# A change to a kernel

A Trainium2 kernel in Tile for eight cores. Each change is traced through the code before it is run; then its result is given, and at the end why.

## The inputs

From the reference program:

~~~python
D_MODEL = 1024
BATCH = 1
SEQ = 1024
DEPTH = 1
CHUNK = 64
Q_BLOCK = 128
SB_HEADS = 8
SB_HEAD_DIM = 64
SB_WIDTH = SB_HEADS * SB_HEAD_DIM
HG_HEADS = 4
HG_HEAD_DIM = 128
HG_WIDTH = HG_HEADS * HG_HEAD_DIM
N_BRANCH = 2
D_FF = 4 * D_MODEL
IN_COLS = 3 * SB_WIDTH + 4 * HG_WIDTH + N_BRANCH * D_MODEL
EPS = 1e-6
kernel_name = "hybrid_stickbreak_hgrn2_gated_merge"
_drawn_inputs = setup_float32
def setup_float32(seed: int = 0) -> dict:
    key = jax.random.key(0)
    ks = jax.random.split(key, 14)
    f32 = jnp.float32
    def nrm(k, shape, fan_in):
        return jax.random.normal(k, shape, f32) * (fan_in ** -0.5)
    return {
        "x": jax.random.normal(ks[0], (BATCH, SEQ, D_MODEL), f32),
        "norm1_g": 1.0 + 0.05 * jax.random.normal(ks[1], (DEPTH, D_MODEL), f32),
        "w_in": nrm(ks[2], (DEPTH, D_MODEL, IN_COLS), D_MODEL),
        "b_gate": 0.05 * jax.random.normal(ks[3], (DEPTH, N_BRANCH * D_MODEL), f32),
        "lb_logits": 0.5 * jax.random.normal(ks[4], (DEPTH + 1, HG_WIDTH), f32),
        "hg_norm_g": 1.0 + 0.05 * jax.random.normal(ks[5], (DEPTH, HG_WIDTH), f32),
        "w_o_sb": nrm(ks[6], (DEPTH, SB_WIDTH, D_MODEL), SB_WIDTH),
        "w_o_hg": nrm(ks[7], (DEPTH, HG_WIDTH, D_MODEL), HG_WIDTH),
        "w_out": nrm(ks[8], (DEPTH, D_MODEL, D_MODEL), D_MODEL),
        "norm2_g": 1.0 + 0.05 * jax.random.normal(ks[9], (DEPTH, D_MODEL), f32),
        "w_ff1": nrm(ks[10], (DEPTH, D_MODEL, D_FF), D_MODEL),
        "w_ff2": nrm(ks[11], (DEPTH, D_FF, D_MODEL), D_FF),
        "final_g": 1.0 + 0.05 * jax.random.normal(ks[12], (D_MODEL,), f32),
    }
def setup_float32(seed=0):
    import zlib
    import numpy as np
    out = dict(_drawn_inputs(seed))
    spreads = {}
    factors = {'b_gate': 6.422, 'lb_logits': 2.921, 'hg_norm_g': 3.533}
    for name, (base, spread) in spreads.items():
        noise = np.random.default_rng([zlib.crc32(name.encode()), seed]).standard_normal(out[name].shape)
        drawn = base * np.exp(spread * noise) if base else spread * noise
        out[name] = __import__('jax').numpy.asarray(drawn.astype(out[name].dtype))
    for name, factor in factors.items():
        out[name] = (out[name] * factor).astype(out[name].dtype)
    return out
def setup_inputs():
    return {k: jnp.asarray(v).astype(jnp.bfloat16) for k, v in setup_float32(0).items()}
~~~

## The kernel

This version passes the check below.

~~~python
from concourse import mybir
import concourse.bass as bass
from concourse.masks import make_identity, make_upper_triangular, make_lower_triangular
BF = mybir.dt.bfloat16
F = mybir.dt.float32
AF = mybir.ActivationFunctionType
ALU = mybir.AluOpType
EPS = 1e-6
GROUPS = [list(range(8))]
NEG = -30000.0
CLAMP = 80.0
BIG = 1.0e30
def input_shard_spec():
    return {"x": (None, ("core_a", "core_b", "hbm"), None)}
def kernel(tc, ins, outs):
    nc = tc.nc
    out = outs[0]
    x = ins["x"]
    w_in = ins["w_in"][0]
    pid = nc.partition_id()
    half = pid % 2
    hp = (pid // 2) * 2
    hd = pid // 2
    def sync_dep(later, earlier):
        tc.add_manual_dep(later.ins, earlier.ins.name, mybir.DependencyInfo(mybir.DependencyClass.Sync, mybir.DependencyReason.DATA), reason="pace")
    def order_dep(later, earlier):
        tc.add_manual_dep(later.ins, earlier.ins.name, mybir.DependencyInfo(mybir.DependencyClass.NoSync, mybir.DependencyReason.DATA), reason="order")
    import contextlib
    es = contextlib.ExitStack()
    per = es.enter_context(tc.sbuf_pool(name="per", bufs=1))
    psum = es.enter_context(tc.psum_pool(name="psum", bufs=1))
    def mm_bank(dt=F, n=512):
        return psum.tile([128, n], dt, tag="mm", bufs=2, name="mmb")
    def z_bank():
        return psum.tile([128, 512], F, tag="z", bufs=4, name="zb")
    W1 = per.tile([128, 8, 4096], BF, tag="W1", name="W1")
    WOS = per.tile([128, 4, 1024], BF, tag="WOS", name="WOS")
    WOH = per.tile([128, 4, 1024], BF, tag="WOH", name="WOH")
    WOUT = per.tile([128, 8, 1024], BF, name="WOUT")
    ident = per.tile([128, 128], BF, name="ident")
    identf = per.tile([128, 128], F, name="identf")
    ones = per.tile([128, 128], BF, name="ones")
    prmT = per.tile([128, 32], F, name="prmT")
    xT = per.tile([128, 8, 128], BF, name="xT")
    fgb = per.tile([128, 1024], BF, name="fgb")
    gT_all = per.tile([128, 2, 8, 128], BF, name="gT_all")
    oR = per.tile([128, 2, 4, 128], BF, name="oR")
    epst = per.tile([128, 1], F, name="epst")
    ph1 = tc.sbuf_pool(name="ph1", bufs=1)
    p1 = ph1.__enter__()
    apool = tc.sbuf_pool(name="att", bufs=1)
    ap = apool.__enter__()
    earlyA = tc.sbuf_pool(name="earlyA", bufs=1, side="right")
    pa = earlyA.__enter__()
    earlyB = tc.sbuf_pool(name="earlyB", bufs=1, side="right")
    pe = earlyB.__enter__()
    xnT = pa.tile([128, 8, 8, 128], BF, name="xnT")
    orecv = per.tile([128, 2, 8, 128], BF, name="orecv")
    st_all = per.tile([128, 8, 128], BF, name="st_all")
    ccm = tc.collective(replica_groups=GROUPS, shared_outs=[xnT[:], gT_all[:], orecv[:], st_all[:]], sems=6)
    cc = ccm.__enter__()
    nc.scalar.preload_act_table_set("natural_log_exp_and_others")
    xo = pa.tile([128, 1024], BF, name="xo")
    nc.sync.dma_start(out=xo[:], in_=x[0])
    prm = pa.tile([16, 128], BF, name="prm")
    nc.scalar.dma_start(out=prm[0:8, :], in_=ins["norm1_g"][0].rearrange("(a b) -> a b", b=128))
    nc.scalar.dma_start(out=prm[8:16, :], in_=ins["norm2_g"][0].rearrange("(a b) -> a b", b=128))
    wv3 = w_in.rearrange("(c p) f -> p c f", p=128)
    whi = pa.tile([128, 8, 128], BF, name="whi")
    wh = [pe.tile([128, 8, 128], BF, name="wh%d" % n) for n in range(3)] + [whi]
    wsb = pa.tile([128, 8, 192], BF, name="wsb")
    wg = pa.tile([128, 8, 2, 128], BF, name="wg")
    def load_wh(n):
        off = (1536, 2560, 3072, 2048)[n]
        return nc.sync.dma_start(out=wh[n][:], in_=wv3[:, :, bass.ds(hd * 128 + off, 128)])
    def load_sb(n):
        return nc.sync.dma_start(out=wsb[:, :, n * 64:(n + 1) * 64], in_=wv3[:, :, bass.ds(pid * 64 + n * 512, 64)])
    load_sb(0)
    load_sb(1)
    load_wh(0)
    load_sb(2)
    make_identity(nc, ident[:])
    make_identity(nc, identf[:])
    nc.vector.memset(ones[:], 1.0)
    nc.vector.memset(epst[:], EPS)
    pp = mm_bank(BF, 1024)
    nc.tensor.transpose(pp[:, 0:16], prm[:], ident[0:16, 0:16])
    nc.vector.tensor_copy(prmT[:, 0:16], pp[:, 0:16])
    g1T = prmT[:, 0:8]
    g2T = prmT[:, 8:16]
    xnm = pa.tile([128, 8, 128], BF, name="xnm")
    ss = p1.tile([128, 1], F, name="ss")
    nc.scalar.activation(xnm[:].rearrange("p c f -> p (c f)"), xo[:], AF.Square, accum_out=ss[:])
    rs = p1.tile([128, 1], F, name="rs")
    nc.scalar.activation(rs[:], ss[:], AF.Ln, scale=1.0 / 1024, bias=epst[:])
    nc.scalar.activation(rs[:], rs[:], AF.Exp, scale=-0.5)
    xn = pa.tile([128, 1024], BF, name="xn")
    nc.vector.tensor_scalar(xn[:], xo[:], rs[:], None, op0=ALU.mult)
    pt = mm_bank(BF, 1024)
    for c in range(8):
        nc.tensor.transpose(pt[:, c * 128:(c + 1) * 128], xn[:, c * 128:(c + 1) * 128], ident[:])
    for q in range(2):
        cs = slice(q * 4, q * 4 + 4)
        ev = nc.vector.tensor_tensor(xnm[:, cs, :], pt[:].rearrange("p (c f) -> p c f", f=128)[:, cs, :],
                                g1T[:, cs].unsqueeze(2).to_broadcast([128, 4, 128]), op=ALU.mult)
        inc = cc.remote_dma_broadcast_einops(xnT[:, cs, :, :], xnm[:, cs, :], remote_sem=cc.sems[q], repeat="R p c f -> S p c R f")
    loads = [load_wh(1), load_wh(2), load_wh(3)]
    sync_dep(loads[0], ev)
    for n in range(2):
        loads.append(nc.sync.dma_start(out=wg[:, :, n, :], in_=wv3[:, :, bass.ds(pid * 128 + 3584 + n * 1024, 128)]))
    prm2 = pa.tile([8, 128], BF, name="prm2")
    nc.vector.memset(prm2[:], 0.0)
    nc.gpsimd.dma_start(out=prm2[0:2, :], in_=ins["lb_logits"][:, bass.ds(hd * 128, 128)])
    nc.gpsimd.dma_start(out=prm2[2:4, :], in_=ins["b_gate"][0].rearrange("(a b) -> a b", b=1024)[:, bass.ds(pid * 128, 128)])
    nc.gpsimd.dma_start(out=prm2[4:5, :], in_=ins["hg_norm_g"][0:1, bass.ds(hd * 128, 128)])
    pp = mm_bank(BF, 1024)
    nc.tensor.transpose(pp[:, 0:8], prm2[:], ident[0:8, 0:8])
    nc.vector.tensor_copy(prmT[:, 16:24], pp[:, 0:8])
    lbd = p1.tile([128, 1], F, name="lbd")
    nc.vector.tensor_tensor(lbd[:], prmT[:, 16:17], prmT[:, 17:18], op=ALU.subtract)
    for q in range(2):
        cc.wait_inc(cc.sems[q], inc, acquire=[xnT[:, q * 4:q * 4 + 4, :, :]])
    pt2 = mm_bank(BF, 1024)
    for c in range(8):
        nc.tensor.transpose(pt2[:, c * 128:(c + 1) * 128], xo[:, c * 128:(c + 1) * 128], ident[:])
    nc.scalar.copy(xT[:].rearrange("p c f -> p (c f)"), pt2[:])
    ut = p1.tile([128, 128], BF, name="ut")
    make_upper_triangular(nc, ut[:], val=1.0, diag=False)
    negtri = p1.tile([128, 128], BF, name="negtri")
    make_lower_triangular(nc, negtri[:], val=-1.0, diag=True)
    negm = p1.tile([128, 128], BF, name="negm")
    make_lower_triangular(nc, negm[:], val=NEG, diag=True)
    negones = p1.tile([128, 128], BF, name="negones")
    nc.vector.memset(negones[:], -1.0)
    mb = p1.tile([128, 128], BF, name="mb")
    nc.gpsimd.memset(mb[:], 1.0)
    mb3 = mb[:].rearrange("p (n w) -> p n w", w=8)
    nc.gpsimd.affine_select(out=mb3, in_=mb3, pattern=[[-8, 16], [0, 8]], compare_op=ALU.is_ge, fill=0.0, base=0, channel_multiplier=1)
    nc.gpsimd.affine_select(out=mb3, in_=mb3, pattern=[[8, 16], [1, 8]], compare_op=ALU.is_ge, fill=0.0, base=0, channel_multiplier=-1)
    m8 = p1.tile([128, 128], BF, name="m8")
    nc.gpsimd.memset(m8[:], 0.0)
    m83 = m8[:].rearrange("p (n w) -> p n w", w=16)
    nc.gpsimd.memset(m83[:, :, 8:16], 1.0)
    nc.gpsimd.affine_select(out=m83, in_=m83, pattern=[[-16, 8], [0, 16]], compare_op=ALU.is_ge, fill=0.0, base=0, channel_multiplier=1)
    nc.gpsimd.affine_select(out=m83, in_=m83, pattern=[[16, 8], [0, 16]], compare_op=ALU.is_ge, fill=0.0, base=7, channel_multiplier=-1)
    par = p1.tile([128, 8], F, name="par")
    nc.gpsimd.memset(par[:], 0.0)
    nc.gpsimd.memset(par[:].rearrange("p (a b) -> p a b", b=2)[:, :, 1:2], 1.0)
    flO = p1.tile([128, 1], F, name="flO")
    nc.vector.tensor_copy(flO[:], par[:, bass.ds(pid, 1)])
    flE = p1.tile([128, 1], F, name="flE")
    nc.vector.tensor_scalar(flE[:], flO[:], -1.0, 1.0, op0=ALU.mult, op1=ALU.add)
    def load(dst, src, depth=4):
        d = nc.sync.dma_start(out=dst, in_=src)
        sync_dep(d, loads[-depth])
        loads.append(d)
    def stream(dst, src, piece):
        n = dst.shape[1]
        for a in range(0, n, piece):
            load(dst[:, a:a + piece, :], src[a * 128:(a + piece) * 128, :].rearrange("(a p) f -> p a f", p=128))
    load(fgb[:], ins["final_g"].rearrange("(a b) -> a b", a=1).to_broadcast([128, 1024]))
    stream(WOS, ins["w_o_sb"][0], 1)
    stream(WOH, ins["w_o_hg"][0], 1)
    stream(WOUT, ins["w_out"][0], 1)
    for a in range(8):
        for hh in range(4):
            load(W1[:, a, hh * 1024:(hh + 1) * 1024], ins["w_ff1"][0, a * 128:(a + 1) * 128, hh * 1024:(hh + 1) * 1024])
    xnf = xnT[:].rearrange("p c a f -> p c (a f)")
    QT = p1.tile([128, 1024], BF, name="QT")
    KT = p1.tile([128, 1024], BF, name="KT")
    nc.vector.memset(KT[64:128, :], 0.0)
    def proj_qk(hh):
        b = mm_bank()
        for c in range(8):
            nc.tensor.matmul(b[:], lhsT=wsb[:, c, 0:128], rhs=xnf[:, c, hh * 512:(hh + 1) * 512], start=(c == 0), stop=(c == 7))
        nc.scalar.activation(QT[:, hh * 512:(hh + 1) * 512], b[:], AF.Copy, scale=0.125)
        nc.vector.tensor_copy(KT[0:64, hh * 512:(hh + 1) * 512], b[64:128, :])
    proj_qk(1)
    osend = p1.tile([128, 2, 8, 128], BF, name="osend")
    nc.vector.memset(osend[:, 0], 0.0)
    incs, exps, pres, seq = [], [None], [], [None]
    Sz = [[p1.tile([128, 512], BF, name="Sx%d%d" % (g, j)) for j in range(2)] for g in range(2)]
    for g in range(2):
        for j in range(2):
            nc.vector.memset(Sz[g][j][:], 0.0)
    Ss = [Sz[0][0], Sz[1][0]]
    gsend = p1.tile([128, 2, 8, 128], BF, name="gsend")
    units = [(i, g) for i in range(7, -1, -1) for g in (1, 0) if i < 4 * (g + 1)]
    def pre():
        i, g = units[len(pres)]
        lo = max(0, i * 128 - g * 512)
        r = slice(lo, 512)
        qs = slice(g * 512 + lo, g * 512 + 512)
        z = z_bank()
        nc.tensor.matmul(z[:, r], lhsT=KT[:, i * 128:(i + 1) * 128], rhs=QT[:, qs], start=True, stop=True)
        e = ap.tile([128, 512], F, tag="ze", bufs=2, name="e")
        x_ = nc.scalar.activation(e[:, r], z[:, r], AF.Exp)
        if seq[0] is not None:
            order_dep(x_, seq[0])
        exps[0] = nc.scalar.activation(e[:, r], e[:, r], AF.Ln, bias=1.0)
        sp = ap.tile([128, 512], BF, tag="sp", bufs=4, name="sp")
        nc.vector.scalar_tensor_tensor(sp[:, r], e[:, r], 80.0, z[:, r], op0=ALU.min, op1=ALU.max)
        if i * 128 >= g * 512:
            nc.vector.tensor_tensor(sp[:, lo:lo + 128], sp[:, lo:lo + 128], ut[:], op=ALU.mult)
        pres.append((z, sp))
    for _ in range(4):
        pre()
    first_units = exps[0]
    vp = p1.tile([128, 8, 128], BF, name="vp")
    b = mm_bank()
    for tb in (7, 6, 5, 4, 3, 2, 1, 0):
        for c in range(8):
            nc.tensor.matmul(b[:, tb * 64:(tb + 1) * 64], lhsT=xnT[:, c, tb, :], rhs=wsb[:, c, 128:192], start=(tb == 7 and c == 0), stop=(c == 7), skip_group_check=True)
    b3 = b[:].rearrange("p (a f) -> p a f", f=64)
    nc.vector.tensor_scalar(vp[:, :, 0:64], b3, flE[:], None, op0=ALU.mult)
    nc.vector.tensor_scalar(vp[:, :, 64:128], b3, flO[:], None, op0=ALU.mult)
    xh = pe.tile([128, 8, 4, 128], BF, name="xh")
    for q in range(4):
        cs = slice(q * 2, q * 2 + 2)
        nc.vector.tensor_copy(xh[:, cs, :, :], xnT[:, cs, bass.ds(half * 4, 4), :])
    xhf = xh[:].rearrange("p c a f -> p c (a f)")
    lb = p1.tile([128, 1], F, name="lb")
    omlb = p1.tile([128, 1], F, name="omlb")
    for t_, sc_ in ((lb, -1.0), (omlb, 1.0)):
        nc.scalar.activation(t_[:], lbd[:], AF.Exp, scale=sc_)
        nc.vector.tensor_scalar(t_[:], t_[:], 1.0, None, op0=ALU.add)
        nc.vector.reciprocal(t_[:], t_[:])
    def proj_h(n):
        b = mm_bank()
        for c in range(8):
            nc.tensor.matmul(b[:], lhsT=wh[n][:, c, :], rhs=xhf[:, c, :], start=(c == 0), stop=(c == 7))
        return b
    pf = proj_h(0)
    sgf = pe.tile([128, 512], F, name="sgf")
    order_dep(nc.scalar.activation(sgf[:], pf[:], AF.Sigmoid), first_units)
    sgn = pe.tile([128, 512], BF, name="sgn")
    nc.scalar.activation(sgn[:], pf[:], AF.Sigmoid, scale=-1.0)
    kT = p1.tile([128, 512], BF, name="kT")
    nc.vector.tensor_scalar(kT[:], sgn[:], omlb[:], None, op0=ALU.mult)
    pq = proj_h(1)
    sgq = pe.tile([128, 512], BF, name="sgq")
    nc.scalar.activation(sgq[:], pq[:], AF.Sigmoid)
    qT = p1.tile([128, 512], BF, name="qT")
    nc.vector.tensor_tensor(qT[:], pq[:], sgq[:], op=ALU.mult)
    pg = proj_h(2)
    sgg = pe.tile([128, 512], BF, name="sgg")
    i_ = nc.scalar.activation(sgg[:], pg[:], AF.Sigmoid)
    last_sig = nc.scalar.preload_act_table_set("natural_log_exp_and_others")
    order_dep(last_sig, i_)
    ggT = p1.tile([128, 512], BF, name="ggT")
    nc.vector.scalar_tensor_tensor(ggT[:], pg[:], prmT[:, 20:21], sgg[:], op0=ALU.mult, op1=ALU.mult)
    seq[0] = last_sig
    proj_qk(0)
    iv = p1.tile([128, 4, 128], BF, name="iv")
    b = mm_bank()
    for tb in range(4):
        for c in range(8):
            last_proj = nc.tensor.matmul(b[:, tb * 128:(tb + 1) * 128], lhsT=xh[:, c, tb, :], rhs=whi[:, c, :], start=(tb == 0 and c == 0), stop=(c == 7), skip_group_check=True)
    nc.vector.tensor_copy(iv[:].rearrange("p a f -> p (a f)"), b[:])
    lf = pe.tile([128, 512], F, name="lf")
    i_ = nc.scalar.activation(lf[:], sgf[:], AF.Ln, scale=omlb[:], bias=lb[:])
    order_dep(i_, last_sig)
    Bx = p1.tile([128, 513], F, name="Bx")
    nc.gpsimd.memset(Bx[:, 0:1], 0.0)
    nc.vector.tensor_tensor_scan(Bx[:, 1:513], ones[:, 0:1].to_broadcast([128, 512]), lf[:], 0.0, op0=ALU.mult, op1=ALU.add)
    B = Bx[:, 1:513]
    earlyB.__exit__(None, None, None)
    wk = tc.sbuf_pool(name="wk", bufs=1, reuse_waits="tile")
    wp = wk.__enter__()
    def hgrn():
        sT = p1.tile([128, 4, 128], BF, name="sT")
        def expmul(args, src, name, clamp=None, scale=1.0):
            E = wp.tile([128, 512], BF, tag="E", bufs=3, name="E")
            order_dep(nc.scalar.activation(E[:], args, AF.Exp, scale=scale), last_sig)
            o = wp.tile([128, 512], BF, tag=name, name=name)
            nc.vector.tensor_tensor(o[:], E[:], src[:], op=ALU.mult)
            return o
        Bv = B.rearrange("p (n w) -> p n w", w=128)
        D = wp.tile([128, 512], F, tag="D", bufs=3, name="D")
        nc.gpsimd.tensor_tensor(D[:].rearrange("p (n w) -> p n w", w=128), Bv, Bv[:, :, 127:128].to_broadcast([128, 4, 128]), op=ALU.subtract)
        ki = expmul(D[:], kT, "ki", scale=-1.0)
        D = wp.tile([128, 512], F, tag="D", bufs=3, name="D")
        st = Bx[:, 0:512].rearrange("p (n w) -> p n w", w=128)[:, :, 0:1]
        nc.vector.tensor_tensor(D[:].rearrange("p (n w) -> p n w", w=128), Bv, st.to_broadcast([128, 4, 128]), op=ALU.subtract)
        qi = expmul(D[:], qT, "qi")
        qG = expmul(B, qT, "qG")
        dec = p1.tile([128, 4], F, name="dec")
        order_dep(nc.scalar.activation(dec[:], D[:].rearrange("p (n w) -> p n w", w=128)[:, :, 127], AF.Exp), last_sig)
        yield
        pk = mm_bank(BF, 1024)
        for c in range(4):
            nc.tensor.transpose(pk[:, c * 128:(c + 1) * 128], ki[:, c * 128:(c + 1) * 128], ident[:])
        kd = p1.tile([128, 512], BF, name="kd")
        nc.scalar.copy(kd[:], pk[:, 0:512])
        pkv = mm_bank()
        for c in range(4):
            nc.tensor.matmul(pkv[:, c * 128:(c + 1) * 128], lhsT=kd[:, c * 128:(c + 1) * 128], rhs=iv[:, c, :], start=(c == 0), stop=True, skip_group_check=True)
        S = p1.tile([128, 4, 128], F, name="S")
        Sb = p1.tile([128, 4, 128], BF, name="Sb")
        nc.vector.tensor_copy(S[:, 0, :], pkv[:, 0:128])
        for c in range(1, 4):
            nc.vector.scalar_tensor_tensor(S[:, c, :], S[:, c - 1, :], dec[:, c:c + 1], pkv[:, c * 128:(c + 1) * 128], op0=ALU.mult, op1=ALU.add)
        nc.vector.tensor_copy(Sb[:], S[:])
        inc = cc.remote_dma_broadcast_einops(st_all[:], Sb[:, 3, :], remote_sem=cc.sems[2], repeat="R p f -> S p R f")
        cc.wait_inc(cc.sems[2], inc, acquire=[st_all[:]])
        Sin = p1.tile([128, 128], BF, name="Sin")
        nc.vector.tensor_scalar(Sin[:], st_all[:, bass.ds(hp, 1), :].rearrange("p a f -> p (a f)"), flO[:], None, op0=ALU.mult)
        yield
        Xs = []
        for h in (64, 32, 16, 8):
            w = 2 * h
            n = 512 // w
            D = wp.tile([128, 512], F, tag="D", bufs=3, name="D")
            Bv = B.rearrange("p (n w) -> p n w", w=w)
            (nc.gpsimd if h in (32, 8) else nc.vector).tensor_tensor(D[:].rearrange("p (n w) -> p n w", w=w), Bv, Bv[:, :, h - 1:h].to_broadcast([128, n, w]), op=ALU.subtract)
            E = wp.tile([128, 512], BF, tag="E", bufs=3, name="E")
            Dv = D[:].rearrange("p (n w) -> p n w", w=w)
            Ew = E[:].rearrange("p (n w) -> p n w", w=w)
            order_dep(nc.scalar.activation(Ew[:, :, 0:h], Dv[:, :, 0:h], AF.Exp, scale=-1.0), last_sig)
            order_dep(nc.scalar.activation(Ew[:, :, h:w], Dv[:, :, h:w], AF.Exp), last_sig)
            X = wp.tile([128, 512], BF, tag="X%d" % h, name="X")
            Xv = X[:].rearrange("p (n w) -> p n w", w=w)
            Ev = E[:].rearrange("p (n w) -> p n w", w=w)
            nc.vector.tensor_tensor(Xv[:, :, 0:h], Ev[:, :, 0:h], kT[:].rearrange("p (n w) -> p n w", w=w)[:, :, 0:h], op=ALU.mult)
            nc.vector.tensor_tensor(Xv[:, :, h:w], Ev[:, :, h:w], qT[:].rearrange("p (n w) -> p n w", w=w)[:, :, h:w], op=ALU.mult)
            Xs.append(X)
            if h == 32:
                yield
        yield
        Bv = B.rearrange("p (n w) -> p n w", w=8)
        D = wp.tile([128, 512], F, tag="D", bufs=3, name="D")
        nc.vector.tensor_tensor(D[:].rearrange("p (n w) -> p n w", w=8), Bv, Bv[:, :, 3:4].to_broadcast([128, 64, 8]), op=ALU.subtract)
        nc.vector.tensor_scalar(D[:], D[:], CLAMP, -CLAMP, op0=ALU.min, op1=ALU.max)
        qb = expmul(D[:], qT, "qb")
        kb = expmul(D[:], kT, "kb", scale=-1.0)
        yield
        pb = mm_bank()
        for c in range(4):
            cs = slice(c * 128, (c + 1) * 128)
            nc.tensor.matmul(pb[:, cs], lhsT=kb[:, cs], rhs=qb[:, cs], start=(c == 0), stop=True, skip_group_check=True)
        t1 = wp.tile([128, 512], F, tag="D", bufs=3, name="t1")
        nc.vector.tensor_scalar(t1[:], pb[:], BIG, -BIG, op0=ALU.min, op1=ALU.max)
        t1b = wp.tile([128, 4, 128], BF, tag="E", bufs=3, name="t1b")
        nc.vector.tensor_tensor(t1b[:], t1[:].rearrange("p (c f) -> p c f", f=128), mb[:].unsqueeze(1).to_broadcast([128, 4, 128]), op=ALU.mult)
        p8 = mm_bank()
        for c in range(4):
            cs = slice(c * 128, (c + 1) * 128)
            nc.tensor.matmul(p8[:, cs], lhsT=Xs[3][:, cs], rhs=Xs[3][:, cs], start=(c == 0), stop=True, skip_group_check=True)
        t8 = wp.tile([128, 4, 128], BF, tag="E", bufs=3, name="t8")
        nc.vector.tensor_tensor(t8[:], p8[:].rearrange("p (c f) -> p c f", f=128), m8[:].unsqueeze(1).to_broadcast([128, 4, 128]), op=ALU.mult)
        nc.vector.tensor_tensor(sT[:], t1b[:], t8[:], op=ALU.add)
        yield
        for X, h in zip(Xs[:3], (64, 32, 16)):
            pl = mm_bank()
            for c in range(4):
                cs = slice(c * 128, (c + 1) * 128)
                nc.tensor.matmul(pl[:, cs], lhsT=X[:, cs], rhs=X[:, cs], start=(c == 0), stop=True, skip_group_check=True)
            plv = pl[:].rearrange("p (c f) -> p c f", f=128)
            for j in range(64 // h):
                s0 = j * 2 * h
                nc.vector.tensor_copy(sT[s0:s0 + h, :, s0 + h:s0 + 2 * h], plv[s0:s0 + h, :, s0 + h:s0 + 2 * h])
        yield
        po = mm_bank()
        for c in range(4):
            cs = slice(c * 128, (c + 1) * 128)
            nc.tensor.matmul(po[:, cs], lhsT=iv[:, c, :], rhs=sT[:, c, :], start=(c == 0), stop=False, skip_group_check=True)
            if c > 0:
                nc.tensor.matmul(po[:, cs], lhsT=Sb[:, c - 1, :], rhs=qi[:, cs], start=False, stop=False, skip_group_check=True)
        nc.tensor.matmul(po[:], lhsT=Sin[:], rhs=qG[:], start=False, stop=True, skip_group_check=True)
        osq = wp.tile([128, 512], BF, tag="E", bufs=3, name="osq")
        nc.scalar.activation(osq[:], po[:], AF.Square)
        pn = mm_bank()
        nc.tensor.matmul(pn[:], lhsT=ones[:], rhs=osq[:], start=True, stop=True)
        orr = wp.tile([128, 512], F, tag="D", bufs=3, name="orr")
        order_dep(nc.scalar.activation(orr[:], pn[:], AF.Ln, scale=1.0 / 128, bias=epst[:]), last_sig)
        nc.scalar.activation(orr[:], orr[:], AF.Exp, scale=-0.5)
        og = wp.tile([128, 512], F, tag="D", bufs=3, name="og")
        nc.vector.tensor_tensor(og[:], orr[:], ggT[:], op=ALU.mult)
        nc.vector.tensor_tensor(osend[:, 0, bass.ds(half * 4, 4), :], po[:].rearrange("p (c f) -> p c f", f=128), og[:].rearrange("p (c f) -> p c f", f=128), op=ALU.mult)
        inc_o = cc.remote_dma_broadcast_einops(orecv[:, 0], osend[:, 0], remote_sem=cc.sems[4], rearrange="R p S f -> S p R f")
        incs.append(inc_o)
        yield
    oT = [None, psum.tile([128, 512], F, tag="oT1", name="oT")]
    def attn():
        for u, (i, g) in enumerate(units):
            z, sp = pres[u]
            if oT[g] is None:
                oT[g] = psum.tile([128, 512], F, tag="oT0", name="oT")
            lo = max(0, i * 128 - g * 512)
            diag = i * 128 >= g * 512
            r = slice(lo, 512)
            nc.tensor.matmul(z[:, r], lhsT=negtri[:], rhs=sp[:, r], start=False, stop=False, skip_group_check=True)
            first = i == 4 * g + 3
            if diag:
                nc.tensor.matmul(z[:, lo:lo + 128], lhsT=ident[:], rhs=negm[:], start=False, stop=first, skip_group_check=True)
            if not first:
                lo2 = lo + 128 if diag else 0
                nc.tensor.matmul(z[:, lo2:512], lhsT=negones[:], rhs=Ss[g][:, lo2:512], start=False, stop=True, skip_group_check=True)
            wt = ap.tile([128, 512], BF, tag="wt", bufs=2, name="wt")
            exps[0] = nc.scalar.activation(wt[:, r], z[:, r], AF.Exp)
            if u < 4:
                order_dep(exps[0], last_sig)
            if i > 0:
                sn = Sz[g][1] if Ss[g] is Sz[g][0] else Sz[g][0]
                nc.vector.tensor_tensor(sn[:, r], Ss[g][:, r], sp[:, r], op=ALU.add)
                Ss[g] = sn
            nc.tensor.matmul(oT[g][:, r], lhsT=vp[:, i, :], rhs=wt[:, r], start=first, stop=(i == 0), skip_group_check=True)
            if len(pres) < len(units):
                pre()
            yield
    def gate(n, hh):
        b = psum.tile([128, 512], F, tag="oT0", name="gb")
        for c in range(8):
            m_ = nc.tensor.matmul(b[:], lhsT=wg[:, c, n, :], rhs=xnf[:, c, hh * 512:(hh + 1) * 512], start=(c == 0), stop=(c == 7))
            order_dep(m_, last_proj)
        nc.scalar.activation(gsend[:, n, hh * 4:hh * 4 + 4, :], b[:].rearrange("p (c f) -> p c f", f=128), AF.Identity, bias=prmT[:, 18 + n:19 + n])
    def gates():
        for n in range(2):
            for hh in range(2):
                gate(n, hh)
                if n == 1 and hh == 1:
                    incs.append(cc.remote_dma_broadcast_einops(gT_all[:], gsend[:], remote_sem=cc.sems[3], rearrange="R p n S f -> S p n R f"))
                yield
    gens = {"u": attn(), "h": hgrn(), "g": gates()}
    for step in "hugugughghuhuhuhuhu":
        next(gens[step])
    for gen in gens.values():
        for _ in gen:
            pass
    earlyA.__exit__(None, None, None)
    pw = es.enter_context(tc.sbuf_pool(name="pw", bufs=1, side="right", reuse_waits="tile"))
    W2a = pw.tile([128, 16, 1024], BF, name="W2a")
    stream(W2a, ins["w_ff2"][0][0:2048], 1)
    for g in range(2):
        nc.vector.tensor_copy(osend[:, 1, g * 4:g * 4 + 4, :], oT[g][:].rearrange("p (c f) -> p c f", f=128))
    inc_o = cc.remote_dma_broadcast_einops(orecv[:, 1], osend[:, 1], remote_sem=cc.sems[5], rearrange="R p S f -> S p R f")
    ov = orecv[:].rearrange("p n (a b) f -> p n a b f", b=2)
    cc.wait_inc(cc.sems[3], incs[0], acquire=[gT_all[:]])
    for n, sem in ((0, 4), (1, 5)):
        cc.wait_inc(cc.sems[sem], inc_o, acquire=[orecv[:, n]])
        nc.vector.tensor_tensor(oR[:, n], ov[:, n, :, 0, :], ov[:, n, :, 1, :], op=ALU.add)
    ccm.__exit__(None, None, None)
    wk.__exit__(None, None, None)
    apool.__exit__(None, None, None)
    ph1.__exit__(None, None, None)
    p2 = es.enter_context(tc.sbuf_pool(name="ph2", bufs=1))
    W2b = p2.tile([128, 16, 1024], BF, name="W2b")
    stream(W2b, ins["w_ff2"][0][2048:4096], 1)
    gS = gT_all
    for n in range(2):
        i_ = nc.scalar.activation(gS[:, n], gT_all[:, n], AF.Sigmoid)
        order_dep(i_, exps[0])
    order_dep(nc.scalar.preload_act_table_set("natural_log_exp_and_others"), i_)
    mT = p2.tile([128, 8, 128], BF, name="mT")
    def wo(W, n, jj, b):
        for j in range(4):
            for k in range(4):
                col = (jj * 4 + j) * 128
                nc.tensor.matmul(b[:, j * 128:(j + 1) * 128], lhsT=W[:, k, col:col + 128], rhs=oR[:, n, k, :], start=(j == 0 and k == 0), stop=(k == 3), skip_group_check=True)
        t = p2.tile([128, 512], BF, tag="mt%d" % n, bufs=2, name="t")
        nc.vector.tensor_tensor(t[:], b[:], gS[:, 1 - n, jj * 4:jj * 4 + 4, :].rearrange("p a f -> p (a f)"), op=ALU.mult)
        return t
    ts = [wo(WOH, 0, jj, z_bank()) for jj in range(2)]
    for jj in range(2):
        t = wo(WOS, 1, jj, z_bank())
        nc.vector.tensor_tensor(mT[:, jj * 4:jj * 4 + 4, :].rearrange("p a f -> p (a f)"), ts[jj][:], t[:], op=ALU.add)
    hT = p2.tile([128, 8, 128], F, name="hT")
    hg = p2.tile([128, 8, 128], BF, name="hg")
    for jj in range(2):
        b = mm_bank()
        for j in range(4):
            for k in range(8):
                col = (jj * 4 + j) * 128
                nc.tensor.matmul(b[:, j * 128:(j + 1) * 128], lhsT=WOUT[:, k, col:col + 128], rhs=mT[:, k, :], start=(j == 0 and k == 0), stop=(k == 7), skip_group_check=True)
        js = slice(jj * 4, jj * 4 + 4)
        nc.vector.tensor_tensor(hT[:, js, :], b[:].rearrange("p (c f) -> p c f", f=128), xT[:, js, :], op=ALU.add)
        nc.vector.tensor_tensor(hg[:, js, :], hT[:, js, :], g2T[:, js].unsqueeze(2).to_broadcast([128, 4, 128]), op=ALU.mult)
    aT = p2.tile([128, 32, 128], BF, name="aT")
    for m4 in range(8):
        b = z_bank()
        for j in range(4):
            for k in range(8):
                col = (m4 * 4 + j) * 128
                nc.tensor.matmul(b[:, j * 128:(j + 1) * 128], lhsT=W1[:, k, col:col + 128], rhs=hg[:, k, :], start=(j == 0 and k == 0), stop=(k == 7), skip_group_check=True)
        r = p2.tile([128, 512], F, tag="rl", bufs=2, name="r")
        nc.scalar.activation(r[:], b[:], AF.Relu)
        nc.vector.tensor_tensor(aT[:, m4 * 4:m4 * 4 + 4, :].rearrange("p a f -> p (a f)"), r[:], r[:], op=ALU.mult)
    h = per.tile([128, 1024], F, tag="WOS", name="h")
    for jj in range(2):
        b = mm_bank()
        for j in range(4):
            nc.tensor.transpose(b[:, j * 128:(j + 1) * 128], hT[:, jj * 4 + j, :], identf[:])
        nc.scalar.copy(h[:, jj * 512:(jj + 1) * 512], b[:])
    junk = p2.tile([128, 1024], BF, name="junk")
    s2 = p2.tile([128, 1], F, name="s2")
    nc.scalar.activation(junk[:], h[:], AF.Square, accum_out=s2[:])
    r2 = p2.tile([128, 1], F, name="r2")
    nc.scalar.activation(r2[:], s2[:], AF.Ln, scale=1.0 / 1024, bias=epst[:])
    nc.scalar.activation(r2[:], r2[:], AF.Exp, scale=-1.0)
    y = per.tile([128, 1024], F, tag="WOH", name="y")
    s3 = p2.tile([128, 2], F, name="s3")
    for hh in range(2):
        b = psum.tile([128, 512], F, tag="oT%d" % hh, name="yb")
        hs = slice(hh * 512, (hh + 1) * 512)
        for k in range(32):
            nc.tensor.matmul(b[:], lhsT=aT[:, k, :], rhs=(W2a if k < 16 else W2b)[:, k % 16, hs], start=(k == 0), stop=(k == 31))
        nc.vector.scalar_tensor_tensor(y[:, hs], b[:], r2[:], h[:, hs], op0=ALU.mult, op1=ALU.add)
        nc.scalar.activation(junk[:, hs], y[:, hs], AF.Square, accum_out=s3[:, hh:hh + 1])
    s4 = p2.tile([128, 1], F, name="s4")
    nc.vector.tensor_tensor(s4[:], s3[:, 0:1], s3[:, 1:2], op=ALU.add)
    r3 = p2.tile([128, 1], F, name="r3")
    nc.scalar.activation(r3[:], s4[:], AF.Ln, scale=1.0 / 1024, bias=epst[:])
    nc.scalar.activation(r3[:], r3[:], AF.Exp, scale=-0.5)
    yo = p2.tile([128, 1024], BF, name="yo")
    fin = per.tile([128, 8, 1024], BF, tag="W1", name="fin")
    with tc.collective(replica_groups=GROUPS, shared_outs=[fin[:]], sems=1) as cc:
        nc.vector.scalar_tensor_tensor(yo[:], y[:], r3[:], fgb[:], op0=ALU.mult, op1=ALU.mult)
        inc = cc.remote_dma_broadcast_einops(fin[:], yo[:], remote_sem=cc.sems[0], repeat="R p f -> S p R f")
        cc.wait_inc(cc.sems[0], inc, acquire=[fin[:]])
    nc.sync.dma_start(out=out[0].rearrange("(r p) f -> p r f", p=128), in_=fin[:])
    es.close()
~~~

## The check

Each version is built for the chip and then run in the instruction-level simulator with its race detector on. The run must end, and the outputs must be finite and agree with the reference within bounds. A version can fail by a data race, a semaphore race, a deadlock, NaN or inf, wrong values, a read of memory that it has not written, or a refusal by the build. The simulator fills memory that was never written with NaN and refuses most reads of bytes that still belong to an earlier tile. Tile gives a tile its slot at its first write; tiles of one tag take their slots in the order in which the code first writes them, while other ready work may be reordered; a deadlock over slots is found when the kernel is built.

## Change 1, to the kernel above

~~~diff
--- before.py
+++ after.py
@@ -1,5 +1,7 @@
 from concourse import mybir
 import concourse.bass as bass
+from concourse.libnrt import get_dma_mask_from_physical, logical_to_physical_core_id
+from concourse.replica_groups import CoreAddress
 from concourse.masks import make_identity, make_upper_triangular, make_lower_triangular
 BF = mybir.dt.bfloat16
 F = mybir.dt.float32
@@ -38,11 +40,9 @@
     WOH = per.tile([128, 4, 1024], BF, tag="WOH", name="WOH")
     WOUT = per.tile([128, 8, 1024], BF, name="WOUT")
     ident = per.tile([128, 128], BF, name="ident")
-    identf = per.tile([128, 128], F, name="identf")
     ones = per.tile([128, 128], BF, name="ones")
     prmT = per.tile([128, 32], F, name="prmT")
     xT = per.tile([128, 8, 128], BF, name="xT")
-    fgb = per.tile([128, 1024], BF, name="fgb")
     gT_all = per.tile([128, 2, 8, 128], BF, name="gT_all")
     oR = per.tile([128, 2, 4, 128], BF, name="oR")
     epst = per.tile([128, 1], F, name="epst")
@@ -80,7 +80,6 @@
     load_wh(0)
     load_sb(2)
     make_identity(nc, ident[:])
-    make_identity(nc, identf[:])
     nc.vector.memset(ones[:], 1.0)
     nc.vector.memset(epst[:], EPS)
     pp = mm_bank(BF, 1024)
@@ -108,14 +107,15 @@
     sync_dep(loads[0], ev)
     for n in range(2):
         loads.append(nc.sync.dma_start(out=wg[:, :, n, :], in_=wv3[:, :, bass.ds(pid * 128 + 3584 + n * 1024, 128)]))
-    prm2 = pa.tile([8, 128], BF, name="prm2")
+    prm2 = pa.tile([16, 128], BF, name="prm2")
     nc.vector.memset(prm2[:], 0.0)
     nc.gpsimd.dma_start(out=prm2[0:2, :], in_=ins["lb_logits"][:, bass.ds(hd * 128, 128)])
     nc.gpsimd.dma_start(out=prm2[2:4, :], in_=ins["b_gate"][0].rearrange("(a b) -> a b", b=1024)[:, bass.ds(pid * 128, 128)])
     nc.gpsimd.dma_start(out=prm2[4:5, :], in_=ins["hg_norm_g"][0:1, bass.ds(hd * 128, 128)])
+    nc.gpsimd.dma_start(out=prm2[8:16, :], in_=ins["final_g"].rearrange("(a b) -> a b", b=128))
     pp = mm_bank(BF, 1024)
-    nc.tensor.transpose(pp[:, 0:8], prm2[:], ident[0:8, 0:8])
-    nc.vector.tensor_copy(prmT[:, 16:24], pp[:, 0:8])
+    nc.tensor.transpose(pp[:, 0:16], prm2[:], ident[0:16, 0:16])
+    nc.vector.tensor_copy(prmT[:, 16:32], pp[:, 0:16])
     lbd = p1.tile([128, 1], F, name="lbd")
     nc.vector.tensor_tensor(lbd[:], prmT[:, 16:17], prmT[:, 17:18], op=ALU.subtract)
     for q in range(2):
@@ -158,7 +158,6 @@
         n = dst.shape[1]
         for a in range(0, n, piece):
             load(dst[:, a:a + piece, :], src[a * 128:(a + piece) * 128, :].rearrange("(a p) f -> p a f", p=128))
-    load(fgb[:], ins["final_g"].rearrange("(a b) -> a b", a=1).to_broadcast([128, 1024]))
     stream(WOS, ins["w_o_sb"][0], 1)
     stream(WOH, ins["w_o_hg"][0], 1)
     stream(WOUT, ins["w_out"][0], 1)
@@ -475,6 +474,16 @@
         js = slice(jj * 4, jj * 4 + 4)
         nc.vector.tensor_tensor(hT[:, js, :], b[:].rearrange("p (c f) -> p c f", f=128), xT[:, js, :], op=ALU.add)
         nc.vector.tensor_tensor(hg[:, js, :], hT[:, js, :], g2T[:, js].unsqueeze(2).to_broadcast([128, 4, 128]), op=ALU.mult)
+    sqh = orecv[:, 0]
+    bst = mm_bank()
+    for jj in range(2):
+        js = slice(jj * 4, jj * 4 + 4)
+        nc.scalar.activation(sqh[:, js, :], hT[:, js, :], AF.Square)
+    for j in range(8):
+        nc.tensor.matmul(bst[:, 0:128], lhsT=ones[:], rhs=sqh[:, j, :], start=(j == 0), stop=(j == 7))
+    rb = p2.tile([128, 1, 128], F, name="rb")
+    nc.scalar.activation(rb[:, 0, :], bst[:, 0:128], AF.Ln, scale=1.0 / 1024, bias=epst[:])
+    nc.scalar.activation(rb[:], rb[:], AF.Exp, scale=-0.5)
     aT = p2.tile([128, 32, 128], BF, name="aT")
     for m4 in range(8):
         b = z_bank()
@@ -482,40 +491,55 @@
             for k in range(8):
                 col = (m4 * 4 + j) * 128
                 nc.tensor.matmul(b[:, j * 128:(j + 1) * 128], lhsT=W1[:, k, col:col + 128], rhs=hg[:, k, :], start=(j == 0 and k == 0), stop=(k == 7), skip_group_check=True)
-        r = p2.tile([128, 512], F, tag="rl", bufs=2, name="r")
-        nc.scalar.activation(r[:], b[:], AF.Relu)
-        nc.vector.tensor_tensor(aT[:, m4 * 4:m4 * 4 + 4, :].rearrange("p a f -> p (a f)"), r[:], r[:], op=ALU.mult)
-    h = per.tile([128, 1024], F, tag="WOS", name="h")
-    for jj in range(2):
-        b = mm_bank()
-        for j in range(4):
-            nc.tensor.transpose(b[:, j * 128:(j + 1) * 128], hT[:, jj * 4 + j, :], identf[:])
-        nc.scalar.copy(h[:, jj * 512:(jj + 1) * 512], b[:])
-    junk = p2.tile([128, 1024], BF, name="junk")
-    s2 = p2.tile([128, 1], F, name="s2")
-    nc.scalar.activation(junk[:], h[:], AF.Square, accum_out=s2[:])
-    r2 = p2.tile([128, 1], F, name="r2")
-    nc.scalar.activation(r2[:], s2[:], AF.Ln, scale=1.0 / 1024, bias=epst[:])
-    nc.scalar.activation(r2[:], r2[:], AF.Exp, scale=-1.0)
-    y = per.tile([128, 1024], F, tag="WOH", name="y")
-    s3 = p2.tile([128, 2], F, name="s3")
-    for hh in range(2):
-        b = psum.tile([128, 512], F, tag="oT%d" % hh, name="yb")
-        hs = slice(hh * 512, (hh + 1) * 512)
-        for k in range(32):
-            nc.tensor.matmul(b[:], lhsT=aT[:, k, :], rhs=(W2a if k < 16 else W2b)[:, k % 16, hs], start=(k == 0), stop=(k == 31))
-        nc.vector.scalar_tensor_tensor(y[:, hs], b[:], r2[:], h[:, hs], op0=ALU.mult, op1=ALU.add)
-        nc.scalar.activation(junk[:, hs], y[:, hs], AF.Square, accum_out=s3[:, hh:hh + 1])
-    s4 = p2.tile([128, 1], F, name="s4")
-    nc.vector.tensor_tensor(s4[:], s3[:, 0:1], s3[:, 1:2], op=ALU.add)
-    r3 = p2.tile([128, 1], F, name="r3")
-    nc.scalar.activation(r3[:], s4[:], AF.Ln, scale=1.0 / 1024, bias=epst[:])
-    nc.scalar.activation(r3[:], r3[:], AF.Exp, scale=-0.5)
-    yo = p2.tile([128, 1024], BF, name="yo")
-    fin = per.tile([128, 8, 1024], BF, tag="W1", name="fin")
-    with tc.collective(replica_groups=GROUPS, shared_outs=[fin[:]], sems=1) as cc:
-        nc.vector.scalar_tensor_tensor(yo[:], y[:], r3[:], fgb[:], op0=ALU.mult, op1=ALU.mult)
-        inc = cc.remote_dma_broadcast_einops(fin[:], yo[:], remote_sem=cc.sems[0], repeat="R p f -> S p R f")
-        cc.wait_inc(cc.sems[0], inc, acquire=[fin[:]])
-    nc.sync.dma_start(out=out[0].rearrange("(r p) f -> p r f", p=128), in_=fin[:])
+        r = p2.tile([128, 4, 128], F, tag="rl", bufs=2, name="r")
+        nc.vector.scalar_tensor_tensor(r[:], b[:].rearrange("p (c f) -> p c f", f=128), 0.0, rb[:].to_broadcast([128, 4, 128]), op0=ALU.max, op1=ALU.mult)
+        nc.scalar.activation(aT[:, m4 * 4:m4 * 4 + 4, :], r[:], AF.Square)
+    fin = per.tile([64, 2, 8, 1024], BF, tag="W1", name="fin")
+    ccm = tc.collective(replica_groups=GROUPS, shared_outs=[fin[:]], sems=2)
+    cc = ccm.__enter__()
+    cc.wait_entry_barrier(synchronizes=[fin[:]])
+    def gather(hf):
+        for arm in tc.SwitchCoreId([mybir.EngineType.Pool], n=128):
+            r = arm.logical % 8
+            base = arm.logical - r
+            dst = logical_to_physical_core_id(base, 0)
+            if r:
+                peer = CoreAddress.from_physical(dst)
+                cc.remote_dma(fin[:, hf, r, :], fin[:, hf, 0, :], remote_sem=cc.sems[hf], pid=peer.pnc, routing_id=peer.rid,
+                              dma_engine_mask=get_dma_mask_from_physical(arm.pa.phys, dst))
+            else:
+                total = sum(bin(get_dma_mask_from_physical(logical_to_physical_core_id(base + k, 0), dst)).count("1") for k in range(1, 8))
+                cc.wait_inc(cc.sems[hf], total, acquire=[fin[:, hf]])
+    for hf in range(2):
+        ts = slice(hf * 64, hf * 64 + 64)
+        yT = p2.tile([128, 8, 64], F, tag="yT", bufs=2, name="yT")
+        sqy = p2.tile([128, 8, 64], BF, tag="sqy", bufs=2, name="sqy")
+        for jj in range(2):
+            b = z_bank()
+            for j in range(4):
+                col = (jj * 4 + j) * 128
+                for k in range(32):
+                    nc.tensor.matmul(b[:, j * 64:(j + 1) * 64], lhsT=(W2a if k < 16 else W2b)[:, k % 16, col:col + 128], rhs=aT[:, k, ts], start=(j == 0 and k == 0), stop=(k == 31), skip_group_check=True)
+            js = slice(jj * 4, jj * 4 + 4)
+            nc.vector.tensor_tensor(yT[:, js, :], b[:, 0:256].rearrange("p (c f) -> p c f", f=64), hT[:, js, ts], op=ALU.add)
+            nc.scalar.activation(sqy[:, js, :], yT[:, js, :], AF.Square)
+        bs = mm_bank()
+        for j in range(8):
+            nc.tensor.matmul(bs[:, 0:64], lhsT=ones[:], rhs=sqy[:, j, :], start=(j == 0), stop=(j == 7))
+        nc.vector.tensor_tensor(yT[:], yT[:], prmT[:, 24:32].unsqueeze(2).to_broadcast([128, 8, 64]), op=ALU.mult)
+        ry = p2.tile([128, 1, 64], F, tag="ry", bufs=2, name="ry")
+        nc.scalar.activation(ry[:, 0, :], bs[:, 0:64], AF.Ln, scale=1.0 / 1024, bias=epst[:])
+        nc.scalar.activation(ry[:], ry[:], AF.Exp, scale=-0.5)
+        yo = p2.tile([128, 8, 64], BF, tag="yo", bufs=1, name="yo")
+        pt = mm_bank(BF, 1024)
+        for jj in range(2):
+            js = slice(jj * 4, jj * 4 + 4)
+            nc.vector.tensor_tensor(yo[:, js, :], yT[:, js, :], ry[:].to_broadcast([128, 4, 64]), op=ALU.mult)
+            for j in range(jj * 4, jj * 4 + 4):
+                nc.tensor.transpose(pt[0:64, j * 128:(j + 1) * 128], yo[:, j, :], ident[:])
+        nc.scalar.copy(fin[:, hf, 0, 0:512], pt[0:64, 0:512])
+        nc.vector.tensor_copy(fin[:, hf, 0, 512:1024], pt[0:64, 512:1024])
+        gather(hf)
+        nc.sync.dma_start(out=out[0].rearrange("(r h p) f -> h p r f", h=2, p=64)[hf], in_=fin[:, hf])
+    ccm.__exit__(None, None, None)
     es.close()
~~~

### Trace

1. The diff, hunk by hunk.
- Imports: two helper modules for physical core ids and DMA masks.
- `per` pool: `identf` and `fgb` go, with their `make_identity` and load.
- `prm2` grows from 8 to 16 rows. `final_g` lands in rows 8:16, and `prmT[:, 16:32]` is filled.
- After `hg`: `sqh = orecv[:, 0]`, one `mm` bank `bst`, and new tile `rb`.
- Feed-forward 1: the relu moves to VectorE with `rb`, and the square moves to ScalarE. `r` is now [128, 4, 128].
- Tail: the token-major `h`/`y` path and the all-to-all broadcast go. Now `fin` is [64, 2, 8, 1024] in tag `W1`, with two semaphores, an entry barrier, `gather(hf)` inside a core switch, and two output DMAs.

2. Parameters. `nc.vector.memset(prm2[:], 0.0)` covers all 16 rows, and then the DMAs fill 0:2, 2:4, 4:5 and 8:16. The transpose of [16, 128] uses `ident[0:16, 0:16]`, and its output columns 0:16 go to `prmT[:, 16:32]`. Row 8+c becomes column 24+c, so `prmT[:, 24:32]` is `final_g` in feature chunks. Columns 16 to 20 keep their meanings. `prmT` has 32 columns. The `loads` list loses one entry, but five or more exist before the first `loads[-4]`: three `wh` plus two `wg`. Closed.

3. Do removed names remain in use? `identf` was read only by the removed fp32 transposes, and `fgb` only by the removed final multiply. `h` and `y` are gone with their readers. The local `ts` slice replaces the list `ts`, whose last read was in the `WOS` loop. Closed.

4. The normalisation. `sqh` overwrites `orecv[:, 0]`. Its last readers are the `oR` adds, which come after `wait_inc` on sems 4 and 5, so all arrivals have landed. Tile orders the write after those reads. Eight matmuls with `ones` into `bst[:, 0:128]`, start at j=0 and stop at j=7, put the sum over 1024 features on every partition, per token. `rb` = exp(-0.5 ln(mean + eps)). Then `r` = max(b, 0)·rb and aT = r². The old form was relu² scaled later by exp(-ln), the same factor. Only one PSUM tensor feeds the VectorE instruction. Values agree.

5. PSUM in the tail. Tag `mm` has two slots. First writes in code order are the two WOUT banks, `bst`, `bs`, `pt`, `bs`, `pt`. Each reader needs only work already issued, so no cycle over slots. Tag `z` has four slots: the eight feed-forward banks, then four `b`. In `b`, for j=0, k=0 `start` clears the bank's bits. Columns 64:128 at j=1 find clear bits and overwrite, then accumulate, which is the one-`first_mm` idiom that the Trainium skill's PSUM page gives. `pt[0:64, ...]` receives bf16 transposes of [128, 64], 128 elements each, even and aligned. Closed.

6. Final norm values. For hf=0 tokens 0:64, for hf=1 tokens 64:128. `yT` = FF2 + hT. `sqy` reads it before the in-place multiply by `final_g`, and Tile tracks that write-after-read. `ry` broadcasts over four chunks. `yo` has one buffer; hf=1 writes wait for the hf=0 transposes, which depend on nothing later. Closed.

7. Space, phase two, in bytes per partition. `per`: W1 65536, WOS and WOH 16384, WOUT 16384, ident and ones 512, prmT 128, xT 2048, gT_all 4096, oR 2048, epst 32 padded, orecv 4096, st_all 2048, total 113312. W2a adds 32768: 146080. `p2`: W2b 32768, mT 2048, mt0 and mt1 4096, hT 4096, hg 2048, aT 8192, rb 512, rl 4096, yT 4096, sqy 2048, ry 512, yo 1024, total 65536. Sum 211616, against about 212800. About 1200 bytes remain. `fin` needs 2·8·1024·2 = 32768 inside a 65536 slot. Fits on the printed tiles.

8. Can a remote write land on the root's W1 while its matmuls still read it? `cc.wait_entry_barrier(synchronizes=[fin[:]])` precedes every gather, and `fin`'s slot follows W1's release. The root's own writes touch index 0 and the arrivals touch r = 1 to 7, so they are disjoint. hf=0 output reads are disjoint from hf=1 arrivals. No race is visible.

9. Semaphores. Arm r=0 waits on `cc.sems[hf]` for `total`, the popcount over seven senders of the same mask function that each sender passes. Each half has its own semaphore, so no increments of one half meet the other's wait. The helper's increment per engine is not printed. The count is consistent on the printed lines.

10. Who writes `fin[:, hf, 1:8]` on each core? In the arms, `dst = logical_to_physical_core_id(base, 0)` is always the group's core 0. For r=3, core 3 sends its `fin[:, hf, 0, :]` to `fin[:, hf, 3, :]` of core 0, and nothing comes back. So on core 0, indices 1 to 7 arrive before `wait_inc(..., acquire=[fin[:, hf]])`. On cores 1 to 7 only the two copies into index 0 write `fin`; indices 1 to 7 receive nothing, in either half.

11. Who reads them? `nc.sync.dma_start(out=out[0].rearrange(...)[hf], in_=fin[:, hf])` stands outside the switch, so every core issues it. On core 3, hf=0, it reads 64 partitions × 8 × 1024 elements, of which 7 × 1024 per partition were never written as `fin`. Does something else make them `fin`'s bytes there? The `wait_inc` with `acquire` is only in arm r=0, and the entry barrier carries no data. The bytes hold `w_ff1` columns loaded into `W1`: half 0 covers the slot's bytes 0 to 16383, and indices 1 to 7 are bytes 2048 to 16383. This is what the check describes as a read of bytes that still belong to an earlier tile.

12. What would the values be if such a read were let through? Finite weights, so not NaN; core 0's output would be right, and the other seven would be wrong in every row outside index 0, besides core r's own rows being placed in row block 0. Whether only core 0's output is compared is not printed. The removed code delivered all eight blocks to every core.

13. Weighing. Arithmetic, banks, slots, space and the semaphore counts hold on the printed lines. The one fault is certain on every schedule: cores 1 to 7 read seven blocks of `fin` per half that nothing there writes. The refusal of stale bytes is met at the first output DMA, before any comparison; wrong values rank second. A pass remains possible if the entry barrier hands the whole of `fin` over as valid and only the root's output counts. The forecast is a read of another tile's data.

Verdict before the run: it reads memory that it has not written, or goes out of bounds (chance of passing: 37 in 100).

### Result

The version read memory that it had not written, or went out of bounds.

~~~text
concourse.bass_interp.WorkerFailure: Worker process crashed during simulation: 3 (exit code 1), 4 (exit code 1), 7 (exit code 1), 8 (exit code 1)
Worker 3 raised RuntimeError: Attempt to read data for sbuf tensor fin_1354 (id: 157) accessed memory that's potentially conflicting with
- W1_107 (line 38, id: 6)
(The other workers' errors are in this exception's `raised`, and on stderr.)
~~~

## Trying a fix

Steps 10 and 11 found this fault. In the message, fin_1354 (id 157) is the `fin` that the output DMA reads on worker 3, and W1_107 (line 38, id 6) owns the slot bytes of indices 1 to 7, which only core 0 receives. The read belongs in the receiving arm.

~~~diff
--- before.py
+++ after.py
@@ -511,4 +511,5 @@
                 total = sum(bin(get_dma_mask_from_physical(logical_to_physical_core_id(base + k, 0), dst)).count("1") for k in range(1, 8))
                 cc.wait_inc(cc.sems[hf], total, acquire=[fin[:, hf]])
+                nc.gpsimd.dma_start(out=out[0].rearrange("(r h p) f -> h p r f", h=2, p=64)[hf], in_=fin[:, hf])
     for hf in range(2):
         ts = slice(hf * 64, hf * 64 + 64)
@@ -541,5 +542,4 @@
         nc.vector.tensor_copy(fin[:, hf, 0, 512:1024], pt[0:64, 512:1024])
         gather(hf)
-        nc.sync.dma_start(out=out[0].rearrange("(r h p) f -> h p r f", h=2, p=64)[hf], in_=fin[:, hf])
     ccm.__exit__(None, None, None)
     es.close()
~~~

Only the core that receives indices 1 to 7 now reads them, after its own arm's count, and the DMA uses Pool, the engine the switch names. No tile or semaphore is added, so space is unchanged. The main risk is that the outputs of the other seven cores are compared too, since they are now never written. A wrong `total` could also show. A pass is somewhat more likely than not. Chance of passing: 62 in 100.

The patched version passed the check.

The run confirms that the store in core 0's arm passes this check, `total` included; the patched version was not run on a chip. The patch cures the fault: the seven cores without the blocks no longer read them. It gives up the SP queue for the store, which Pool now issues. Entry barrier, gather and both halves stay as the change wrote them. The other seven cores now store nothing, so the patch does not serve a caller that needs a separate `out` from each core.

## Why change 1 failed

The deciding rule, that most reads of bytes still owned by an earlier tile are refused, is the check's. Before the change, the broadcast filled all eight blocks of `fin` on every core, so a store issued by every core was safe.

The refusal is the simulator's; a run without it would store old `w_ff1` bytes from seven cores into their `out`. If `out` is one shared tensor or is read from each core, that is wrong data; the printed code does not say which, so the harm is unclear (not run).

The trace in hindsight. The forecast was right, and by the right cause, found in steps 10 and 11.

Step 3 holds: no removed name is read afterwards. Step 7 holds on a recount of its sizes: 113312 + 32768 + 65536 = 211616.

Step 10 is wrong in one detail: the arrivals need not come before `wait_inc`. The call only announces the count and executes nothing; it is this core's later uses of `fin[:, hf]`, such as the patched store in the same arm, that wait for it.

Step 9 rested on unprinted helper code; the patched version keeps that count and passes. Step 12 left open whose output is compared; the patched version, where only core 0 stores, shows that core 0's store suffices for the check.

To carry over. When an all-core gather becomes a gather to one core, check that every later read of the gathered blocks runs only on the core that receives them, above all a store left after the core switch. A core may still read the block that it wrote itself.
